# A change to a kernel

A Trainium2 kernel in raw Bass. Each change is traced through the code before it is run; then its result is given, and at the end why.

## The inputs

From the reference program:

~~~python
D_MODEL = 1024
BATCH = 1
SEQ = 2048
DEPTH = 1
N_MIXERS = 2
NORM_EPS = 1e-6
GLA_HEADS = 4
GLA_DK = D_MODEL // 2
GLA_DV = D_MODEL
GLA_DK_HEAD = GLA_DK // GLA_HEADS
GLA_DV_HEAD = GLA_DV // GLA_HEADS
GLA_RANK = 16
GLA_TAU = 16.0
GLA_CHUNK = 64
GLA_IN = 2 * GLA_DK + GLA_DV + GLA_RANK + GLA_DV
DSW_HEADS = 16
DSW_HEAD_DIM = D_MODEL // DSW_HEADS
DSW_WIDTH = DSW_HEADS * DSW_HEAD_DIM
DSW_GROUPS = ((128, 1), (512, 4), (2048, 16))
N_GROUPS = len(DSW_GROUPS)
DSW_IN = N_GROUPS * 3 * DSW_WIDTH + DSW_WIDTH
REL_BUCKETS = 32
REL_MAX_DIST = 2048
CTX_LEN = 256
GRID_W = 64
D_MIX = D_MODEL
D_ATTN = D_MIX // 2
D_CONV = D_MIX - D_ATTN
HEAD_DIM = 64
N_Q_HEADS = D_ATTN // HEAD_DIM
N_KV_HEADS = 2
GROUP = N_Q_HEADS // N_KV_HEADS
ROPE_AXIS_DIM = HEAD_DIM // 2
ROPE_THETA = 10000.0
Q_BLOCK = 128
CONV_WIDTH = 31
CONV_PAD = (CONV_WIDTH - 1) // 2
EPS = 1e-6
Q_LO, Q_HI = 0, D_ATTN
K_LO, K_HI = Q_HI, Q_HI + N_KV_HEADS * HEAD_DIM
D_IN = ZC_HI
def setup_inputs(seed=0):
    out = dict(first_inputs(seed))
    for name, value in second_inputs(seed + 1).items():
        if name != "x":
            out[name + "_2"] = value
    return out
def setup_inputs(seed=0):
    import zlib
    import numpy as np
    out = dict(_drawn_inputs(seed))
    spreads = {}
    factors = {'ctx_2': 8.0,
     'b_mod_2': 4.063,
     'norm_w_2': 3.521,
     'q_norm_w_2': 8.0,
     'k_norm_w_2': 8.0,
     'conv_b_2': 8.0,
     'conv_ln_w_2': 4.416,
     'conv_ln_b_2': 8.0,
     'b_pw_2': 8.0}
    for name, (base, spread) in spreads.items():
        noise = np.random.default_rng([zlib.crc32(name.encode()), seed]).standard_normal(out[name].shape)
        drawn = base * np.exp(spread * noise) if base else spread * noise
        out[name] = __import__('jax').numpy.asarray(drawn.astype(out[name].dtype))
    for name, factor in factors.items():
        out[name] = (out[name] * factor).astype(out[name].dtype)
    return out
~~~

## The kernel

This version passes the check below. Parts that the changes do not touch are left out, as marked.

~~~python
from contextlib import ExitStack
import numpy as np
import concourse.bass as bass
from concourse import mybir
F32 = mybir.dt.float32
F32R = mybir.dt.float32r
U32 = mybir.dt.uint32
ALU = mybir.AluOpType
ACT = mybir.ActivationFunctionType
AX_X = mybir.AxisListType.X
ds = bass.ds
P = 128
SEQ, D = 2048, 1024
KT = D // P
# ... lines 15 to 18 left out
UP = 1
GLA_H, GLA_DK, GLA_DV, RANK, CHUNK = 4, 128, 256, 16, 64
# ... lines 21 to 27 left out
GROUPS, GROUP_GAP = 4, 32
GROUP_ROWS = GROUP_GAP * (GROUPS - 1) + 2
# ... lines 30 to 41 left out
def pools(nc, ctx, phase):
    def sb(name, shape, dt=F32):
        return ctx.enter_context(nc.sbuf_tensor(f"{phase}_{name}", shape, dt))
    def ps(name, shape, dt=F32):
        return ctx.enter_context(nc.psum_tensor(f"{phase}_{name}", shape, dt))
    made = []
    starters = (nc.sync, nc.scalar, nc.vector, nc.gpsimd, nc.tensor)
    def sem(name):
        made.append(nc.alloc_semaphore(f"{phase}_{name}"))
        starters[len(made) % len(starters)].sem_inc(made[-1], UP)
        return made[-1]
    ctx.callback(lambda: clear(nc, made))
    return sb, ps, sem
def modulation(nc, d, keep):
    with ExitStack() as ctx:
        sb, ps, sem = pools(nc, ctx, "mod")
        SLOTS, WC = 4, 512
        NS = 3 * D // WC
        vrows = sb("vrows", [P, P])
        ctan = sb("ctan", [P, 24])
        wslab = [sb(f"wslab{s}", [P, KT, WC]) for s in range(SLOTS)]
        ps_cols = ps("ps_cols", [P, P])
        rows = sb("rows", [GROUP_ROWS, 3 * D])
        bank = [ps(f"bank{i}", [P, WC]) for i in range(2)]
        ps_mod = ps("ps_mod", [P, 24])
        ps_sum = ps("ps_sum", [P, TB])
        square, root, step_t, total, mean = (sb(n, s) for n, s in (
            ("square", [P, 2, TB]), ("root", [P, TB]), ("step_t", [P, TB]), ("total", [P, TB]), ("mean", [P, TB])))
        ones = keep["ones"]
        rows_clear, rows_landed, consts_landed = sem("rows_clear"), sem("rows_landed"), sem("consts_landed")
        parts_clear, group_sum_landed = sem("parts_clear"), sem("group_sum_landed")
# ... lines 73 to 85 stand in the diff
        nc.all_engine_barrier()
        with nc.Block() as block:
            @block.sync
            def _(sp):
                for n in range(NS):
                    if n >= SLOTS:
# ... lines 92 to 98 stand in the diff
                    sp.dma_start(keep["w_raw"][n][:], w_in[:, :, P * n:P * (n + 1)]).then_inc(keep["w_landed"][n], 16)
                sp.dma_start(keep["glr_raw"][:], w_in[:, :, GLA_VEND:GLA_VEND + RANK]).then_inc(keep["consts"], 16)
                for name, src in (("sel", "sel"), ("reset", "reset"), ("w_alpha", "gla_w_alpha")):
                    sp.dma_start(keep[name][:], d[src]).then_inc(keep["consts"], 16)
            @block.scalar
            def _(act):
                act.dma_start(ident[:], d["ident"]).then_inc(consts_landed, 16)
                act.dma_start(group_sum[:], d["group_sum"]).then_inc(group_sum_landed, 16)
                act.dma_start(ones[:], d["ones"]).then_inc(ones_landed, 16)
# ... lines 108 to 117 left out
                act.wait_ge(parts_clear, UP + 1)
                def square_x(chunks):
                    act.wait_ge(x_landed, UP + 16)
                    for c in chunks:
                        if c >= 2:
                            act.wait_ge(x_added, UP + max(c - 2, 1))
# ... lines 124 to 141 stand in the diff
            @block.tensor
            def _(pe):
# ... lines 144 to 150 stand in the diff
                        pe.wait_ge(row_copied, UP + GROUPS * (n - 1))
                    for k in range(KT):
                        g = k % GROUPS
# ... lines 154 to 167 stand in the diff
                dve.memset(vrows[:], 0.0).then_inc(rows_clear, 1)
                dve.wait_ge(cols_made, UP + 1)
                dve.tensor_copy(cols[:], ps_cols[:]).then_inc(cols_copied, 1)
                dve.wait_ge(tanh_made, UP + 1)
                dve.wait_ge(cols_copied, UP + 1)
# ... lines 173 to 176 left out
                for c in range(1, KT):
                    dve.wait_ge(x_squared, UP + c + 1)
                    if c > 1:
                        dve.wait_ge(x_added, UP + c - 1)
                    dve.tensor_tensor(total[:], square[:, 0, :] if c == 1 else total[:], square[:, c % 2, :], ALU.add).then_inc(x_added, 1)
                dve.wait_ge(x_summed, UP + 1)
                dve.tensor_scalar(mean[:], ps_sum[:], 1.0 / D, EPS, ALU.mult, ALU.add).then_inc(x_mean, 1)
# ... lines 184 to 197 stand in the diff
    dve.scalar_tensor_tensor(t, t, -0.5, y, ALU.mult, ALU.mult).then_inc(step, 1)
    dve.wait_ge(step, UP + n + 2)
    dve.scalar_tensor_tensor(y, t, 1.5, y, ALU.add, ALU.mult).then_inc(step, 2)
SMALL_STEPS = 14
def small_rsqrt(dve, y, v, t, step, n):
# ... lines 203 to 208 left out
def gla_block(nc, d, keep):
# ... lines 210 to 218 left out
    with ExitStack() as ctx:
        sb, ps, sem = pools(nc, ctx, "gla")
        cols, modv, gains, ident = keep["cols"], keep["modv"], keep["gains"], keep["ident"]
# ... lines 222 to 224 left out
        a_hi, a_lo = keep["a_hi"], keep["a_lo"]
        xr = keep["xr"]
# ... lines 227 to 236 left out
        glr_raw, w_alpha, sel, reset, ones = (keep[n] for n in ("glr_raw", "w_alpha", "sel", "reset", "ones"))
        glr_hi = sb("glr_hi", [P, KT, RANK], F32R)
# ... lines 239 to 244 left out
        on = sb("on", [P, D])
        ost = sb("ost", [P, 4, GLA_H])
        G = [ps(f"bank_g{i}", [P, TB]) for i in range(2)]
        T = [ps(f"bank_t{i}", [P, TB]) for i in range(2)]
        A = ps("bank_a", [P, TB])
        KV = ps("bank_kv", [P, TB])
        O = ps("bank_o", [P, 2, TB])
        def kv_at(h, c):
# ... lines 253 to 260 stand in the diff
        pair_landed = [sem(f"pair_landed{s}") for s in range(3)]
        w_kept = [sem(f"w_kept{s}") for s in range(3)]
        w2_rounded, w2_rest, w2_kept = sem("w2_rounded"), sem("w2_rest"), sem("w2_kept")
        w_rounded, w_rest, proj, proj_out = sem("w_rounded"), sem("w_rest"), sem("proj"), sem("proj_out")
        glr_done, glr_copied, z, zc, zstep, la, scan = (
            sem(n) for n in ("glr_done", "glr_copied", "z", "zc", "zstep", "la", "scan"))
# ... lines 267 to 281 left out
        WC = TB
        NS = 3 * D // WC
        csil, group_sum = keep["csil"], keep["group_sum"]
        wslab = (v_tok[:].rearrange("p t n -> p (t n)").rearrange("p (k n) -> p k n", k=KT), o_t)
        mod_row = [on[0:GROUP_ROWS, WC * i:WC * (i + 1)] for i in range(2)]
        mod_bank, mod_at = T[1], O[:, 0, 0:6 * KT].rearrange("p (j v) -> p j v", v=2)
        slab_landed = [sem(f"slab_landed{i}") for i in range(2)]
        rows_clear, slab_used, row_copied, row_turned, mod_step = (
            sem(n) for n in ("rows_clear", "slab_used", "row_copied", "row_turned", "mod_step"))
# ... lines 291 to 294 left out
        u_of = {part: d[part].rearrange("(c p) t -> p c t", p=P) for part in ("u_hi", "u_lo")}
        def tok(t):
            return slice(P * t, P * (t + 1))
        nc.all_engine_barrier()
        with nc.Block() as block:
            @block.sync
            def _(sp):
# ... lines 302 to 307 left out
                def keep_split(n):
                    sp.wait_ge(w_rest, UP + n + 1)
                    for part, tile in (("w1_hi", w_hi[n % 3]), ("w1_lo", w_lo[n % 3])):
                        sp.dma_start(d[part][n], tile[:].rearrange("p k n -> p (k n)").bitcast(F32)).then_inc(w_kept[n % 3], 16)
                def load_pair(n):
# ... lines 313 to 318 left out
                    for part, tile in (("w1_hi", w_hi[n % 3]), ("w1_lo", w_lo[n % 3])):
                        sp.dma_start(tile[:].rearrange("p k n -> p (k n)").bitcast(F32), d[part][j]).then_inc(pair_landed[n % 3], 16)
# ... lines 321 to 327 left out
                def keep_later(m):
                    sp.wait_ge(w2_rest, UP + m + 1)
                    for part, tile in (("w2_hi", w2_hi), ("w2_lo", w2_lo)):
                        sp.dma_start(d[part][m], tile[:].rearrange("p k n -> p (k n)").bitcast(F32)).then_inc(w2_kept, 16)
# ... lines 332 to 336 left out
                def store_u(b):
                    sp.wait_ge(u_lo_made, UP + b * 8 + 8)
                    for part, src in (("u_hi", o_t), ("u_lo", xr)):
                        sp.dma_start(u_of[part][:, :, ds(b * TB, TB)], src[:]).then_inc(u_stored, 16)
                def load_early_pair(n):
                    for part, tile in (("w2_hi", keep["w_hi"][n]), ("w2_lo", keep["w_lo"][n])):
                        sp.dma_start(tile[:].rearrange("p k n -> p (k n)").bitcast(F32), d[part][n]).then_inc(pair_early[n], 16)
                def load_early_u():
                    for half in range(2):
                        chunks = slice(4 * half, 4 * half + 4)
                        for part, dst in (("u_hi", a_hi), ("u_lo", a_lo)):
                            sp.dma_start(dst[:, chunks, :].bitcast(F32), u_of[part][:, chunks, 0:TB]).then_inc(u_early[half], 16)
# ... lines 349 to 351 left out
                for b in range(NB):
                    for j in range(NW):
# ... lines 354 to 365 left out
                        if 0 <= c < KT:
                            sp.wait_ge(x1, UP + b * 8 + max(c - 1, 0))
                            sp.dma_start(xrc[:, c % 2, :], x_t[:, c, b * TB:(b + 1) * TB]).then_inc(xr_landed[c % 2], 16)
                            if c in (1, 2) and b + 1 < NB:
                                half = slice(4 * (c - 1), 4 * c)
                                sp.wait_ge(y_lo, UP + b * 8 + 4 * c)
                                sp.dma_start(xr[:, half, :], x_t[:, half, (b + 1) * TB:(b + 2) * TB]).then_inc(x_landed[c - 1], 16)
# ... lines 373 to 389 left out
            def _(pool):
                pool.memset(att[:], 0.0).then_inc(cleared, 1)
                pool.memset(s_in[:, 0, :, :], 0.0).then_inc(cleared, 1)
                def later_rest(b, j):
                    m = later_tile(b, j)
                    if m is not None:
                        pool.wait_ge(w2_rounded, UP + m + 1)
                        pool.tensor_tensor(w2_lo[:], w_raw[m % 2][:], w2_hi[:].bitcast(F32), ALU.subtract).then_inc(w2_rest, 1)
                def ahead(n):
                    later_rest(n // NW, n % NW)
                    if n + 1 < NW:
                        pool.wait_ge(w_rounded, UP + n + 2)
                        pool.tensor_tensor(w_lo[(n + 1) % 3][:], w_raw[(n + 1) % 2][:], w_hi[(n + 1) % 3][:].bitcast(F32),
                                           ALU.subtract).then_inc(w_rest, 1)
# ... lines 404 to 429 left out
            def _(pe):
                def gemm(group, s, banks=G, first_wait=None, between=None):
# ... lines 432 to 437 left out
                    for k in range(KT):
# ... lines 439 to 442 left out
                        for n, (w, a) in enumerate(((hi, a_hi), (hi, a_lo), (lo, a_hi))):
# ... lines 444 to 446 left out
                def sum_squares_of_x(b):
                    pe.wait_ge(x_added, UP + b * (KT - 1))
                    pe.matmul(O[:, 1, :], ones[:], eb[:, 2, :], start=True, stop=True).then_inc(x_summed, 1)
# ... lines 450 to 452 left out
                def sum_squares_of_h(b):
                    pe.wait_ge(u_added, UP + (b + 1) * (KT - 1))
                    pe.wait_ge(tv, UP + b + 1)
                    pe.matmul(O[:, 0, :], ones[:], xr[:, 2, :], start=True, stop=True).then_inc(u_sum, 1)
                def modulate(n):
                    pe.wait_ge(slab_landed[n % 2], UP + 16 * (n // 2) + 16)
                    pe.wait_ge(row_copied, UP + GROUPS * n)
                    for k in range(KT):
                        g = k % GROUPS
                        last = pe.matmul(mod_bank[GROUP_GAP * g:GROUP_GAP * g + 2, :], csil[:].rearrange("p (v k) -> p k v", k=KT)[:, k, 1:3],
                                         wslab[n % 2][:, k, :], start=(k < GROUPS), stop=(k >= KT - GROUPS))
                    last.then_inc(slab_used, 1)
                def turn_row(n):
                    pe.wait_ge(row_copied, UP + GROUPS * (n + 1))
                    for i in range(WC // P):
                        last = pe.matmul(mod_at[:, 4 * n + i, :], mod_row[n % 2][:, P * i:P * (i + 1)], group_sum[:], start=True, stop=True)
# ... lines 469 to 482 left out
                def unit(b, t):
                    u = b * PER + t
                    def kv_of(h):
                        for c in range(2):
                            half = slice(64 * c, 64 * c + 64)
# ... lines 488 to 494 left out
                    def across(h):
                        pe.wait_ge(smid, UP + u * 4 + h + 1)
                        for c, state in ((0, s_in[:, t % 2, h, :]), (1, s_mid[:, h, :])):
                            half = slice(CHUNK * c, CHUNK * (c + 1))
# ... lines 499 to 520 left out
                pe.wait_ge(consts, UP + 64)
                pe.wait_ge(cleared, UP + 2)
                pe.wait_ge(glr_split, UP + 2)
                for b in range(0, NB):
                    pe.wait_ge(ot_copied, UP + b * 8)
                    for k in range(KT):
                        pe.wait_ge(h_lo, UP + b * 8 + k + 1)
                        for n, (w, a) in enumerate(((glr_hi, a_hi), (glr_hi, a_lo), (glr_lo, a_hi))):
# ... lines 529 to 531 left out
                    for g in range(0, 2):
                        for s in range(4):
                            pe.wait_ge(proj_out, UP + b * 16 + g * 4 + s)
# ... lines 535 to 538 left out
                            if b == 0 and 1 <= j <= NS:
                                turn_row(j - 1)
                            if b == 0 and j < NS:
# ... lines 542 to 545 left out
                    for h, bank in enumerate((O[:, 0, :], O[:, 1, :], A[:], KV[:])):
                        pe.matmul(bank, w_alpha[:, tok(h)], glr_t[:], start=True, stop=True).then_inc(z, 1)
                    def transpose_v(j):
                        pe.wait_ge(proj_out, UP + b * 16 + 8 + j + 2)
# ... lines 550 to 553 left out
                    for j in range(8):
                        pe.wait_ge(proj_out, UP + b * 16 + 8 + j)
# ... lines 556 to 562 left out
                    for t in range(PER):
                        unit(b, t)
                        for i in range(2):
                            r = 2 * t + i
                            if r < 2:
                                pe.wait_ge(proj_out, UP + b * 16 + 17)
# ... lines 569 to 583 left out
            def _(act):
                def round_next(group, s):
                    n = group * 4 + s + 1
                    if n < NW:
# ... lines 588 to 591 left out
                        act.activation(w_hi[n % 3][:], w_raw[n % 2][:], ACT.Copy).then_inc(w_rounded, 1)
                    m = later_tile((n - 1) // NW, (n - 1) % NW)
                    if m is not None:
                        act.wait_ge(w_landed[m % 2], UP + 16 * (NW // 2) + 16 * (m // 2) + 16)
                        act.wait_ge(w2_kept, UP + 32 * m)
                        act.activation(w2_hi[:], w_raw[m % 2][:], ACT.Copy).then_inc(w2_rounded, 1)
                def squares_of_x(b, half):
                    act.wait_ge(x_landed[half], UP + 16 * b)
                    for c in range(4 * half, 4 * half + 4):
                        if c >= 2:
                            act.wait_ge(x_added, UP + (b - 1) * (KT - 1) + max(c - 2, 1))
                        act.activation(tmp[:, 2 + c % 2, :], xr[:, c, :], ACT.Square).then_inc(x_sq, 1)
                def root_of_x(b):
                    act.wait_ge(x_mean, UP + b)
                    act.activation(eb[:, 1, :], eb[:, 0, :], ACT.Ln).then_inc(x_ln, 1)
# ... lines 607 to 614 stand in the diff
                    act.wait_ge(tv, UP + b + 1)
                    act.activation(eb[:, 1, :], eb[:, 0, :], ACT.Ln).then_inc(tln, 1)
                    act.wait_ge(tln, UP + b + 1)
                    act.activation(eb[:, 1, :], eb[:, 1, :], ACT.Exp, scale=-0.5).then_inc(trs0, 1)
                def square_h1(b, c):
                    act.wait_ge(h1, UP + b * 8 + c + 1)
                    act.wait_ge(h_lo, UP + (b + 2) * 8)
                    if c >= 2:
                        act.wait_ge(u_added, UP + b * (KT - 1) + max(c - 2, 1))
                    act.activation(xr[:, c % 2, :], o_t[:, c, :], ACT.Square).then_inc(u_sq, 1)
# ... lines 625 to 629 left out
                def round_u(b, c):
                    act.wait_ge(h1_stored, UP + b * 16 + 16)
                    act.wait_ge(u_scaled, UP + b * 8 + c + 1)
                    act.activation(o_t[:, c, :].bitcast(F32R), xr[:, c, :], ACT.Identity, bias=modv[:, 1, c:c + 1]).then_inc(u_hi_made, 1)
# ... lines 634 to 641 left out
                        act.activation(tmp[:, n, :].rearrange("p (h i) -> p h i", h=4), src, ACT.Exp, scale=scale).then_inc(exps, 1)
                    ends = zb[:, :, tok(t)].rearrange("p h (c i) -> p h c i", c=2)[:, :, :, CHUNK - 1]
                    act.activation(dec[:], ends, ACT.Exp, scale=1 / 16).then_inc(exps, 1)
                def load_slab(n):
                    act.dma_start(wslab[n % 2][:] if n % 2 else wslab[0], d["w_mod_2"].rearrange("(k p) n -> p k n", p=P)[:, :, WC * n:WC * (n + 1)]
# ... lines 647 to 658 stand in the diff
                    for j in range(8):
                        round_next(b * 8 + j // 4, j % 4)
                        act.wait_ge(proj, UP + b * NW + j + 1)
                        act.activation(qk[:, j // 4, j % 4, :], G[j % 2][:], ACT.Copy,
                                       scale=float(GLA_DK) ** -0.5 if j < 4 else 1.0).then_inc(proj_out, 1)
                        if b == 0 and 1 <= j < NS - 1:
                            act.wait_ge(slab_used, UP + j)
# ... lines 666 to 678 left out
                    for h, bank in enumerate((O[:, 0, :], O[:, 1, :], A[:], KV[:])):
                        act.wait_ge(z, UP + b * 4 + h + 1)
                        act.activation(zb[:, h, :], bank, ACT.Identity, bias=cols[:, at0 + h:at0 + h + 1]).then_inc(zc, 1)
                    for j in range(8):
# ... lines 683 to 688 left out
                        act.activation(tmp[:, 4 + j % 2, :], G[j % 2][:], ACT.Copy).then_inc(proj_out, 1)
# ... lines 690 to 696 left out
                        if j == 2:
                            act.wait_ge(zstep, UP + b * 3 + 2)
                            act.activation(eb[:], eb[:], ACT.Ln, bias=1.0).then_inc(zstep, 1)
                    def copy_kdt(t):
                        act.wait_ge(kd_done, UP + b * PER + t + 1)
                        act.activation(kdt[:].rearrange("p h i -> p (h i)"), KV[:], ACT.Copy).then_inc(kdt_copied, 1)
                    copy_kdt(0)
                    for t in range(PER):
# ... lines 705 to 713 left out
                        for h in range(GLA_H):
                            act.activation(on[:, GLA_DV * h:GLA_DV * (h + 1)], O[:, h // 2, GLA_DV * (h % 2):GLA_DV * (h % 2 + 1)],
                                           ACT.Copy, scale=ost[:, 2, h:h + 1]).then_inc(on_done, 1)
                        if t + 1 < PER:
                            decays(b, t + 1)
                        for i in range(2):
                            r = 2 * t + i
                            if i == 1:
                                round_next(b * 8 + 4 + t // 2, 2 * (t % 2) + 1)
                                act.wait_ge(u_stored, UP + b * 32)
                                for half in range(2):
                                    act.wait_ge(ot, UP + u * 2 + half + 1)
                                    act.activation(o_t[:, 4 * half:4 * half + 4, tok(t)], T[half][:].rearrange("p (c i) -> p c i", c=4),
                                                   ACT.Copy).then_inc(ot_copied, 1)
# ... lines 728 to 734 left out
                    for c in range(KT):
                        act.wait_ge(y_done, UP + b * 8 + c + 1)
                        act.activation(a_hi[:, c, :], xr[:, c, :], ACT.Copy).then_inc(y_hi, 1)
# ... lines 738 to 750 left out
                    if b + 1 < NB:
                        for c in range(KT):
                            round_h(b + 1, c)
                        square_x1(KT - 1)
            @block.vector
            def _(dve):
                def add_squares_of_x(b, chunks):
                    for c in chunks:
                        dve.wait_ge(x_sq, UP + (b - 1) * 8 + c + 1)
                        if c == 1:
                            dve.wait_ge(exps, UP + b * PER * 5)
                        else:
                            dve.wait_ge(x_added, UP + (b - 1) * (KT - 1) + c - 1)
                        dve.tensor_tensor(eb[:, 2, :], tmp[:, 2, :] if c == 1 else eb[:, 2, :], tmp[:, 2 + c % 2, :], ALU.add).then_inc(x_added, 1)
                def mean_of_x(b):
                    dve.wait_ge(x_summed, UP + b)
                    dve.tensor_scalar(eb[:, 0, :], O[:, 1, :], 1.0 / D, EPS, ALU.mult, ALU.add).then_inc(x_mean, 1)
                def newton_of_x(b):
                    dve.wait_ge(x_rs0, UP + b)
                    newton_rsqrt(dve, eb[:, 1, :], eb[:, 0, :], eb[:, 2, :], x_step, (b - 1) * 4)
                    dve.wait_ge(x_step, UP + b * 4)
                def scale_x(b, chunks):
                    for c in chunks:
                        dve.scalar_tensor_tensor(xr[:, c, :], xr[:, c, :], gains[:, 0, c:c + 1], eb[:, 1, :], ALU.mult, ALU.mult).then_inc(x_scaled, 1)
                def split_h(b):
                    for c in range(KT):
                        dve.wait_ge(h_hi, UP + b * 8 + c + 1)
                        dve.scalar_tensor_tensor(a_lo[:, c, :], xr[:, c, :], modv[:, 0, c:c + 1], a_hi[:, c, :].bitcast(F32),
                                                 ALU.add, ALU.subtract).then_inc(h_lo, 1)
# ... lines 780 to 788 left out
                def add_h1_squares(b, c):
# ... lines 790 to 792 left out
                    dve.tensor_tensor(xr[:, 2, :], xr[:, 0, :] if c == 1 else xr[:, 2, :], xr[:, c % 2, :], ALU.add).then_inc(u_added, 1)
                def split_u(b):
# ... lines 795 to 800 left out
                    newton_rsqrt(dve, u_root, u_mean, xr[:, 3, :], u_step, b * 4)
                    dve.wait_ge(u_step, UP + b * 4 + 4)
                    def rest_of_u(c):
                        dve.wait_ge(u_hi_made, UP + b * 8 + c + 1)
                        dve.scalar_tensor_tensor(xr[:, c, :].bitcast(F32R), xr[:, c, :], modv[:, 1, c:c + 1], o_t[:, c, :],
                                                 ALU.add, ALU.subtract).then_inc(u_lo_made, 1)
                    for c in range(KT):
                        dve.scalar_tensor_tensor(xr[:, c, :], o_t[:, c, :], gains[:, 1, c:c + 1], u_root, ALU.mult, ALU.mult).then_inc(u_scaled, 1)
# ... lines 809 to 811 left out
                def logdiffs(b, t):
# ... lines 813 to 819 left out
                    dve.tensor_tensor(d1, bt, mid, ALU.subtract).then_inc(dif, 1)
                    dve.tensor_tensor(d2, end, bt, ALU.subtract).then_inc(dif, 1)
# ... lines 822 to 824 left out
                    dve.wait_ge(exps, UP + u * 5 + 3)
                    dve.wait_ge(o_done, UP + u * 4)
                    dve.tensor_tensor(qe[:], qk[:, 0, :, tok(t)], e1, ALU.mult).then_inc(qs_dve, 1)
                    dve.tensor_tensor(qb[:], qk[:, 0, :, tok(t)], e3, ALU.mult).then_inc(qs_dve, 1)
                dve.wait_ge(proj_out, UP + 1)
                dve.tensor_tensor(glr_lo[:], glr_raw[:], glr_hi[:].bitcast(F32), ALU.subtract).then_inc(glr_split, 1)
# ... lines 831 to 837 stand in the diff
                    dve.wait_ge(row_turned, UP + max(n - 1, 0))
                    for g in range(GROUPS):
                        part = slice(GROUP_GAP * g, GROUP_GAP * g + 2)
                        dve.tensor_copy(mod_row[n % 2][part, :], mod_bank[part, :]).then_inc(row_copied, 1)
                for n in range(NS):
                    copy_row(n)
                dve.wait_ge(row_turned, UP + NS)
                for v in range(1, 3):
                    dve.tensor_tensor(modv[:, v, :], mod_at[:, :, v - 1], col("b_mod_2"), ALU.add).then_inc(mod_step, 1)
                dve.wait_ge(mod_step, UP + 2)
                for v in range(1, 3):
                    dve.scalar_tensor_tensor(gains[:, v, :], modv[:, v, 8:16], 1.0, col("norm_w_2"), ALU.add, ALU.mult).then_inc(mod_step, 1)
                dve.wait_ge(mod_step, UP + 4)
                for b in range(0, NB):
# ... lines 852 to 854 left out
                    for j in range(8):
# ... lines 856 to 859 left out
                        if j == 2:
                            dve.wait_ge(zstep, UP + b * 3 + 3)
                            dve.scalar_tensor_tensor(eb[:], zb[:], 0.0, eb[:], ALU.min, ALU.subtract).then_inc(la, 1)
# ... lines 863 to 875 left out
                    def gate_y(c):
                        dve.scalar_tensor_tensor(xr[:, c, :], xr[:, c, :], keep["half_gn"][:, c % 2:c % 2 + 1], o_t[:, c, :],
                                                 ALU.mult, ALU.mult).then_inc(y_done, 1)
                    mask_scores(0)
                    for t in range(PER):
# ... lines 881 to 898 left out
                        for i in range(2):
# ... lines 900 to 910 left out
                            dve.scalar_tensor_tensor(xr[:, r, :], tmp[:, 4 + r % 2, :], 1.0, G[r % 2][:], ALU.add, ALU.mult).then_inc(r_done, 1)
                    def rest_of_y(c):
                        dve.wait_ge(y_hi, UP + b * 8 + c + 1)
                        dve.tensor_tensor(a_lo[:, c, :], xr[:, c, :], a_hi[:, c, :].bitcast(F32), ALU.subtract).then_inc(y_lo, 1)
# ... lines 915 to 926 left out
                    def add_x(c):
                        dve.wait_ge(proj, UP + b * NW + NPROJ + c + 1)
                        dve.wait_ge(xr_landed[c % 2], UP + b * 64 + 16 * (c // 2) + 16)
                        dve.scalar_tensor_tensor(o_t[:, c, :], G[c % 2][:], modv[:, 0, 16 + c:17 + c], xrc[:, c % 2, :],
# ... lines 931 to 946 left out
                    if b + 1 < NB:
                        split_h(b + 1)
# ... lines 949 to 953 left out
HD, NQH, NKV = 64, 8, 2
# ... lines 955 to 958 left out
def projections(nc, d, keep):
# ... lines 960 to 976 left out
    with ExitStack() as ctx:
        sb, ps, sem = pools(nc, ctx, "proj")
        cols, modv, gains, ident = keep["cols"], keep["modv"], keep["gains"], keep["ident"]
        u_hi, u_lo = [keep["a_hi"], sb("u_hi1", [P, KT, TB], F32R)], [keep["a_lo"], sb("u_lo1", [P, KT, TB], F32R)]
# ... lines 981 to 1003 left out
        consts, cleared, conv_w_turned, conv_w_done = (sem(n) for n in ("consts", "cleared", "conv_w_turned", "conv_w_done"))
# ... lines 1005 to 1035 left out
        ones_landed = sem("ones_landed")
        x_landed, x_sq, x_ms, x_ln, x_rs0, x_step, x_n, x_t, x_u, x_hi, x_lo = (
            sem(n) for n in ("x_landed", "x_sq", "x_ms", "x_ln", "x_rs0", "x_step", "x_n", "x_t", "x_u", "x_hi", "x_lo"))
# ... lines 1039 to 1053 left out
        with nc.Block() as block:
            @block.sync
            def _(sp):
                for i in range(NC):
                    sp.dma_start(x_ctx[:, i, :, :], d["ctx_2"][P * i:P * (i + 1), :].rearrange("p (h n) -> p h n", h=2)).then_inc(x_landed, 16)
                sp.dma_start(head_ones[:], d["head_ones"]).then_inc(ones_landed, 16)
                for dst, src in ((head_sum[:], "head_sum"), (spread_raw, "head_spread"), (ones[:], "ones"), (conv_rows, "conv_w_2")):
                    sp.dma_start(dst, d[src]).then_inc(consts, 16)
                def load_u(b):
                    for part, dst in (("u_hi", u_hi), ("u_lo", u_lo)):
                        sp.dma_start(dst[b % 2][:].bitcast(F32), d[part].rearrange("(c p) t -> p c t", p=P)[:, :, b * TB:(b + 1) * TB]
# ... lines 1065 to 1155 left out
            def _(pe):
                def turn_conv_w():
                    pe.wait_ge(consts, UP + 64)
# ... lines 1159 to 1174 left out
                def project_ctx(hi, lo, bank, done):
                    for k in range(KT):
                        pe.wait_ge(x_lo, UP + k + 1)
                        for n, (w, u) in enumerate(((hi, u_ctx_hi), (hi, u_ctx_lo), (lo, u_ctx_hi))):
                            last = pe.matmul(bank[:, 0:CTX], w[:, k, :], u[:, k, :], start=(k == 0 and n == 0),
                                             stop=(k == KT - 1 and n == 2))
                    last.then_inc(done, 1)
                def sum_ctx():
                    pe.wait_ge(ones_landed, UP + 16)
# ... lines 1184 to 1249 left out
            def _(act):
# ... lines 1251 to 1259 left out
                def load_pair(n):
                    j = n % NW
                    for part, tile in (("w2_hi", w_hi[n % RING]), ("w2_lo", w_lo[n % RING])):
                        act.dma_start(tile[:].rearrange("p k n -> p (k n)").bitcast(F32), d[part][j]).then_inc(pair_landed[n % RING], 16)
                def shift_ctx(c):
# ... lines 1265 to 1267 left out
                    act.activation(u_ctx[:, c % 2, 0:CTX], (BV, BQ)[c % 2][:, 0:CTX], ACT.Identity, bias=modv[:, 2, c:c + 1],
                                   scale=gains[:, 2, c:c + 1]).then_inc(x_u, 1)
                act.activation(spare[:], ident[:, 0:1], ACT.Copy).then_inc(evac, 1)
                act.wait_ge(cleared, UP + 3)
                act.wait_ge(x_landed, UP + 16 * NC)
                for i in range(NC):
                    if i:
                        act.wait_ge(x_sq, UP + i)
                    act.activation(zout[:], x_ctx[:, i, :, :], ACT.Square, accum_out=x_st[:, 0, i:i + 1]).then_inc(x_sq, 1)
                act.wait_ge(consts, UP + 64)
                act.activation(head_spread[:].rearrange("p a b -> p (a b)"), spread_raw, ACT.Copy).then_inc(spread_ready, 1)
# ... lines 1279 to 1481 left out
def attention(nc, d, keep):
# ... lines 1483 to 1495 left out
    with ExitStack() as ctx:
        sb, ps, sem = pools(nc, ctx, "att")
# ... lines 1498 to 1567 left out
        with nc.Block() as block:
# ... lines 1569 to 1639 left out
            def _(pe):
                def piece(i, s, g, p):
                    qt, n = PIECES[p]
                    width = min(TB, KEYS - TB * n)
                    rows = slice(HD * (p % 2), HD * (p % 2 + 1))
# ... lines 1645 to 1720 left out
            def _(act):
# ... lines 1722 to 1724 left out
                def round_q(i, s):
# ... lines 1726 to 1729 left out
                    act.activation(q_c[s][:], q_raw[s][:], ACT.Copy).then_inc(q_hi_done, 1)
                def read_row(i, s):
                    act.wait_ge(row_done, UP + i + 1)
                    act.activation(q_b[s][HD:HD + 1, :], M[0][HD:HD + 1, :], ACT.Copy).then_inc(row_read, 1)
                def finish(i, s):
                    act.wait_ge(pv_done, UP + (i + 1) * NPR)
                    need(act, o_done, i)
                    act.activation(o_hi[:], O[HD:P, :], ACT.Copy).then_inc(o_hi_done, 1)
                def round_w(n):
                    act.wait_ge(w_landed[n % 2], UP + 16 * (n // 2) + 16)
                    if n < 2:
                        act.activation(wp_hi[:, 2 * n:2 * n + 2, :], w_raw[n % 2].rearrange("p (k n) -> p k n", k=2), ACT.Copy,
                                       scale=0.5).then_inc(w_hi_done, 1)
                    else:
                        act.activation(wo_hi[:, n - 2, :], w_raw[n % 2], ACT.Copy).then_inc(w_hi_done, 1)
# ... lines 1745 to 1756 left out
                def tanh_y(k):
                    act.wait_ge(normed, UP + k + 1)
                    act.activation(tanhs[k], y[:, k, :], ACT.Tanh, scale=0.5, bias=half_lnb[:, k:k + 1]).then_inc(tanh_done, 1)
                def round_y(k):
                    act.wait_ge(swished, UP + k + 1)
                    act.activation(c_hi[:, k, :], y[:, k, :], ACT.Copy).then_inc(c_hi_done, 1)
                def body(i, s, g, before, after):
                    for kt in range(NKT):
# ... lines 1765 to 1782 left out
                        if kt == 3 and at_step(i, 1):
                            at0 = VROWS["conv_ln_b_2"][0]
                            act.activation(half_lnb[:], cols[:, at0:at0 + NC], ACT.Copy, scale=0.5).then_inc(lnb_done, 1)
# ... lines 1786 to 1794 left out
                act.wait_ge(ones_landed, UP + 16)
                for g in range(NKV):
                    act.activation(k_b[g][HD:HD + 1, :], ones[HD:HD + 1, 0:1].broadcast_to([1, KEYS]), ACT.Copy, scale=-1.0).then_inc(ones_row, 1)
# ... lines 1798 to 1810 left out
            def _(dve):
                def split_q(i, s):
                    dve.wait_ge(q_hi_done, UP + i + 1)
                    need(dve, s_done, (i - 1) * NKT)
                    dve.tensor_tensor(q_a[s][HD:P, :], q_raw[s][HD:P, :], q_c[s][HD:P, :].bitcast(F32), ALU.subtract).then_inc(q_lo_done, 1)
# ... lines 1816 to 1848 left out
                def rest_wp(n):
                    dve.wait_ge(w_hi_done, UP + n + 1)
                    dve.scalar_tensor_tensor(wp_lo[:, 2 * n:2 * n + 2, :], w_raw[n % 2].rearrange("p (k n) -> p k n", k=2), 0.5,
                                             wp_hi[:, 2 * n:2 * n + 2, :].bitcast(F32), ALU.mult, ALU.subtract).then_inc(wp_lo_done, 1)
# ... lines 1853 to 1885 left out
                def rest_y(k):
                    dve.wait_ge(c_hi_done, UP + k + 1)
                    dve.tensor_tensor(c_lo[:, k, :], y[:, k, :], c_hi[:, k, :].bitcast(F32), ALU.subtract).then_inc(c_lo_done, 1)
# ... lines 1889 to 1941 left out
def output(nc, d, keep):
    NC = 4
    TILES = NC + KT
    with ExitStack() as ctx:
        sb, ps, sem = pools(nc, ctx, "out")
        cols, modv, ident = keep["cols"], keep["modv"], keep["ident"]
# ... lines 1948 to 1964 left out
        (biased, mean_sum, centred, squared, var_sum, var_done, ln_done, rs0_done, rs_step, normed, tanh_done, shifted, swished, c_hi_done,
         c_lo_done, y_added, sq_added, y_landed, w_hi_done, w_lo_done, wp_lo_done, lnb_done, ones_landed) = (
# ... lines 1967 to 1975 left out
        with nc.Block() as block:
# ... lines 1977 to 2006 left out
            def _(pe):
                def sums(b, bank, ready, src, done):
                    pe.wait_ge(ready, UP + (b + 1) * (NC - 1))
                    pe.matmul(bank[:], ones[:], src, start=True, stop=True).then_inc(done, 1)
                def product(b, n, kts, w_hi, w_lo, cols_of, a_hi, a_lo, ready):
# ... lines 2012 to 2017 left out
                    for k in range(kts):
                        pe.wait_ge(ready, UP + b * kts + k + 1)
                        for i, (w, a) in enumerate(((w_hi, a_hi), (w_hi, a_lo), (w_lo, a_hi))):
# ... lines 2021 to 2025 left out
                with pe.Fori(0, NB) as b:
                    for j in range(NC):
                        product(b, j, NC, wp_hi, wp_lo, slice(P * j, P * (j + 1)), c_hi, c_lo, c_lo_done)
                    for c in range(KT):
                        product(b, NC + c, KT, wo_hi, wo_lo, slice(P * c, P * (c + 1)), f_hi, f_lo, f_lo_done)
# ... lines 2031 to 2035 left out
            def _(act):
# ... lines 2037 to 2049 left out
                def tanh_y(b):
                    for k in range(NC):
                        act.wait_ge(normed, UP + 4 * b + k + 1)
                        act.wait_ge(swished, UP + 4 * b + k)
                        act.activation(th[:], y[:, k, :], ACT.Tanh, scale=0.5, bias=half_lnb[:, k:k + 1]).then_inc(tanh_done, 1)
                def round_y(b):
                    if not isinstance(b, int):
                        act.wait_ge(prod, UP + TILES * b - KT)
                    for k in range(NC):
                        act.wait_ge(swished, UP + 4 * b + k + 1)
                        act.activation(c_hi[:, k, :], y[:, k, :], ACT.Copy).then_inc(c_hi_done, 1)
                with act.Fori(0, NB) as b:
                    act.wait_ge(prod, UP + TILES * b)
                    for k in range(KT):
                        act.wait_ge(gated, UP + 8 * b + k + 1)
                        act.activation(f_hi[:, k, :], z[:, k, :], ACT.Copy).then_inc(f_hi_done, 1)
# ... lines 2066 to 2075 left out
            def _(dve):
# ... lines 2077 to 2112 left out
                def rest_y(b):
                    for k in range(NC):
                        dve.wait_ge(c_hi_done, UP + 4 * b + k + 1)
                        dve.tensor_tensor(c_lo[:, k, :], y[:, k, :], c_hi[:, k, :].bitcast(F32), ALU.subtract).then_inc(c_lo_done, 1)
                def rest_f(b, k):
                    dve.wait_ge(f_hi_done, UP + 8 * b + k + 1)
                    dve.tensor_tensor(f_lo[:, k, :], z[:, k, :], f_hi[:, k, :].bitcast(F32), ALU.subtract).then_inc(f_lo_done, 1)
                dve.tensor_scalar(half_gate[:], modv[:, 1, 16:24], 0.5, None, ALU.mult).then_inc(gate_halved, 1)
# ... lines 2121 to 2154 left out
def mixing_and_projections(nc, d, keep):
    with ExitStack() as ctx:
        sb, _, sem = pools(nc, ctx, "mid")
        keep = dict(keep, a_hi=sb("a_hi", [P, KT, TB], F32R), a_lo=sb("a_lo", [P, KT, TB], F32R), x1=sb("x1", [P, KT, TB]),
                    w_hi=[sb(f"w_hi{s}", [P, KT, P], F32R) for s in range(4)],
                    w_lo=[sb(f"w_lo{s}", [P, KT, P], F32R) for s in range(4)],
                    u_early=[sem(f"u_early{h}") for h in range(2)], pair_early=[sem(f"pair_early{s}") for s in range(4)])
        with ExitStack() as first:
            sb, _, sem = pools(nc, first, "first")
            early = dict(keep, xr=sb("xr", [P, 8, TB]), w_raw=[sb(f"w_raw{s}", [P, KT, P]) for s in range(2)],
# ... lines 2165 to 2170 stand in the diff
        projections(nc, d, keep)
def attention_and_output(nc, d, keep):
    with ExitStack() as ctx:
        sb, _, sem = pools(nc, ctx, "end")
        k_a0, k_b0 = sb("k_a0", [P, KEYS], F32R), sb("k_b0", [P, KEYS], F32R)
        keep = dict(keep, k_a0=k_a0, k_b0=k_b0, wo_hi=sb("wo_hi", [P, KT, D], F32R), wo_lo=sb("wo_lo", [P, KT, D], F32R),
# ... lines 2177 to 2182 left out
def program(nc, d, phases=PHASES):
    with ExitStack() as ctx:
        keep = {"ident": ctx.enter_context(nc.sbuf_tensor("ident_sb", [P, P], F32)),
                "cols": ctx.enter_context(nc.sbuf_tensor("cols", [P, P], F32)),
                "modv": ctx.enter_context(nc.sbuf_tensor("modv", [P, 3, 24], F32)),
                "gains": ctx.enter_context(nc.sbuf_tensor("gains", [P, 3, 8], F32)),
                "half_gn": ctx.enter_context(nc.sbuf_tensor("half_gn", [P, 2], F32))}
        for phase in phases:
            phase(nc, d, keep)
def shape_constants():
# ... lines 2193 to 2208 left out
    group_sum = np.zeros((GROUP_ROWS, 2), np.float32)
    for g in range(0, GROUP_ROWS, GROUP_GAP):
        group_sum[g, 0] = group_sum[g + 1, 1] = 1.0
    return {"ident": np.eye(P, dtype=np.float32), "group_sum": group_sum, "sel": sel, "reset": reset, "ones": np.ones((P, P), np.float32),
# ... lines 2213 to 2237 left out
~~~

## The check

Each version is built for the chip and then run in the instruction-level simulator with its race detector on. The run must end, and the outputs must be finite and agree with the reference within bounds. A version can fail by a data race, a semaphore race, a deadlock, NaN or inf, wrong values, a read of memory that it has not written, or a refusal by the build. The simulator fills memory that was never written with NaN and refuses most reads of bytes that still belong to an earlier tile. The race detector takes semaphore waits and drains, with what follows from them, as order. Queue order serves between TensorE's matmuls and transposes, except in the row-tile case below; on another engine it does not order a compute instruction's write after an earlier compute instruction's read, whatever the distance. It also counts as data races, when nothing orders them, two engines on one PSUM bank and 32-partition quadrant, reads included; two matmuls from different row tiles of one tiling mode into one bank and quadrant; and two Pool instructions in which different Q7 cores both read or both write the same 16 partitions, the cores being counted from each operand's start partition. A wait on an engine's compute instruction covers its earlier compute instructions. Most reads of SBUF or PSUM bytes last written under another tensor's name are refused, padding included.

## Change 1, to the kernel above

~~~diff
--- before.py
+++ after.py
@@ -73,13 +73,13 @@
         cols_made, cols_copied, tanh_made, silu_made = (
             sem("cols_made"), sem("cols_copied"), sem("tanh_made"), sem("silu_made"))
         slab_landed = [sem(f"slab_landed{s}") for s in range(SLOTS)]
-        slab_used, row_copied = sem("slab_used"), sem("row_copied")
+        slab_used, row_copied, last_copied = sem("slab_used"), sem("row_copied"), sem("last_copied")
         mods_made, mod_step = sem("mods_made"), sem("mod_step")
-        x_landed, ones_landed, x_squared, x_added, x_summed, x_mean, x_ln, x_rs0, x_step, x_scaled = (
-            sem(n) for n in ("x_landed", "ones_landed", "x_squared", "x_added", "x_summed", "x_mean", "x_ln", "x_rs0", "x_step", "x_scaled"))
+        x_landed, ones_landed, x_squared, x_added, x_summed, x_mean, x_ln, x_rs0, x_step, x_normed, x_scaled = (
+            sem(n) for n in ("x_landed", "ones_landed", "x_squared", "x_added", "x_summed", "x_mean", "x_ln", "x_rs0", "x_step", "x_normed", "x_scaled"))
         cols, modv, gains, ident = keep["cols"], keep["modv"], keep["gains"], keep["ident"]
         csil, group_sum = keep["csil"], keep["group_sum"]
-        xr = keep["xr"]
+        xr, a_hi, a_lo, h_hi, h_lo = (keep[n] for n in ("xr", "a_hi", "a_lo", "h_hi", "h_lo"))
         def col(name):
             at, n = VROWS[name]
             return cols[:, at:at + n]
@@ -92,7 +92,7 @@
                         sp.wait_ge(slab_used, UP + n - SLOTS + 1)
                     sp.dma_start(wslab[n % SLOTS][:], d["ada_w"].rearrange("(k p) n -> p k n", p=P)[:, :, WC * n:WC * (n + 1)]
                                  ).then_inc(slab_landed[n % SLOTS], 16)
-                    if n == 1:
+                    if n == 0:
                         sp.dma_start(xr[:], d["x_t"].rearrange("(c p) t -> p c t", p=P)[:, :, 0:TB]).then_inc(x_landed, 16)
                 w_in = d["gla_w_in"].rearrange("(k p) n -> p k n", p=P)
                 for n in range(2):
@@ -124,18 +124,21 @@
                         act.activation(square[:, c % 2, :], xr[:, c, :], ACT.Square).then_inc(x_squared, 1)
                 for n in range(NS):
                     act.wait_ge(slab_used, UP + n + 1)
-                    for g in range(GROUPS):
+                    for g in range(GROUPS if n < NS - 1 else GROUPS // 2):
                         part = slice(GROUP_GAP * g, GROUP_GAP * g + 1)
                         act.activation(rows[part, WC * n:WC * (n + 1)], bank[n % 2][part, :], ACT.Copy).then_inc(row_copied, 1)
+                    if n == 0:
+                        square_x(range(0, 4))
+                    if n == 1:
+                        square_x(range(4, KT))
                     if n == 2:
-                        square_x(range(0, 4))
-                    if n == 3:
-                        square_x(range(4, KT))
-                    if n == 4:
                         act.wait_ge(x_mean, UP + 1)
                         act.activation(root[:], mean[:], ACT.Ln).then_inc(x_ln, 1)
                         act.wait_ge(x_ln, UP + 1)
                         act.activation(root[:], root[:], ACT.Exp, scale=-0.5).then_inc(x_rs0, 1)
+                for c in range(KT):
+                    act.wait_ge(x_scaled, UP + c + 1)
+                    act.activation(a_hi[:, c, :], xr[:, c, :], ACT.Identity, bias=modv[:, 0, c:c + 1]).then_inc(h_hi, 1)
             @block.gpsimd
             def _(pool):
                 pool.memset(rows[:], 0.0).then_inc(parts_clear, 1)
@@ -144,7 +147,14 @@
                 pe.wait_ge(consts_landed, UP + 16)
                 pe.wait_ge(rows_landed, UP + 16 * (len(VROWS) + 2))
                 pe.transpose(ps_cols[:], vrows[:], ident[:]).then_inc(cols_made, 1)
+                def turn_rows(n):
+                    pe.wait_ge(row_copied, UP + GROUPS * (n + 1) - (GROUPS // 2 if n == NS - 1 else 0))
+                    if n == NS - 1:
+                        pe.wait_ge(last_copied, UP + GROUPS // 2)
+                    for j in range(KT // 2 * n, KT // 2 * (n + 1)):
+                        pe.matmul(ps_mod[:, j:j + 1], rows[:, P * j:P * (j + 1)], group_sum[:, 0:1], start=True, stop=True)
                 pe.wait_ge(silu_made, UP + 1)
+                pe.wait_ge(group_sum_landed, UP + 16)
                 for n in range(NS):
                     pe.wait_ge(slab_landed[n % SLOTS], UP + 16 * (n // SLOTS) + 16)
                     if n >= 2:
@@ -154,14 +164,13 @@
                         last = pe.matmul(bank[n % 2][GROUP_GAP * g:GROUP_GAP * g + 1, :], csil[:, k:k + 1], wslab[n % SLOTS][:, k, :],
                                          start=(k < GROUPS), stop=(k >= KT - GROUPS))
                     last.then_inc(slab_used, 1)
-                    if n == 4:
+                    if n:
+                        turn_rows(n - 1)
+                    if n == 2:
                         pe.wait_ge(ones_landed, UP + 16)
                         pe.wait_ge(x_added, UP + KT - 1)
                         pe.matmul(ps_sum[:], ones[:], total[:], start=True, stop=True).then_inc(x_summed, 1)
-                pe.wait_ge(group_sum_landed, UP + 16)
-                pe.wait_ge(row_copied, UP + GROUPS * NS)
-                for j in range(3 * KT):
-                    pe.matmul(ps_mod[:, j:j + 1], rows[:, P * j:P * (j + 1)], group_sum[:, 0:1], start=True, stop=True)
+                turn_rows(NS - 1)
                 pe.drain().then_inc(mods_made, 1)
             @block.vector
             def _(dve):
@@ -184,14 +193,29 @@
                 dve.wait_ge(x_rs0, UP + 1)
                 newton_rsqrt(dve, root[:], mean[:], step_t[:], x_step, 0)
                 dve.wait_ge(x_step, UP + 4)
+                for c in range(KT):
+                    dve.tensor_tensor(xr[:, c, :], xr[:, c, :], root[:], ALU.mult).then_inc(x_normed, 1)
+                dve.wait_ge(slab_used, UP + NS)
+                for g in range(GROUPS // 2, GROUPS):
+                    part = slice(GROUP_GAP * g, GROUP_GAP * g + 1)
+                    dve.tensor_copy(rows[part, WC * (NS - 1):WC * NS], bank[(NS - 1) % 2][part, :]).then_inc(last_copied, 1)
                 dve.wait_ge(mods_made, UP + 1)
                 dve.tensor_tensor(modv[:, 0, :], ps_mod[:], col("ada_b"), ALU.add).then_inc(mod_step, 1)
                 dve.wait_ge(mod_step, UP + 3)
                 dve.scalar_tensor_tensor(gains[:, 0, :], modv[:, 0, 8:16], 1.0, col("norm_g"), ALU.add, ALU.mult).then_inc(mod_step, 1)
                 dve.wait_ge(mod_step, UP + 4)
+                def rest_h(c):
+                    dve.wait_ge(h_hi, UP + c + 1)
+                    dve.scalar_tensor_tensor(a_lo[:, c, :], xr[:, c, :], modv[:, 0, c:c + 1], a_hi[:, c, :].bitcast(F32), ALU.add, ALU.subtract
+                                             ).then_inc(h_lo, 1)
                 for c in range(KT):
-                    dve.scalar_tensor_tensor(xr[:, c, :], xr[:, c, :], gains[:, 0, c:c + 1], root[:], ALU.mult, ALU.mult).then_inc(x_scaled, 1)
-                dve.wait_ge(x_scaled, UP + KT)
+                    dve.wait_ge(x_normed, UP + c + 1)
+                    dve.tensor_scalar(xr[:, c, :], xr[:, c, :], gains[:, 0, c:c + 1], None, ALU.mult).then_inc(x_scaled, 1)
+                    if c >= 2:
+                        rest_h(c - 2)
+                rest_h(KT - 2)
+                rest_h(KT - 1)
+                dve.wait_ge(h_lo, UP + KT)
 def newton_rsqrt(dve, y, v, t, step, n):
     dve.tensor_tensor(t, v, y, ALU.mult).then_inc(step, 1)
     dve.wait_ge(step, UP + n + 1)
@@ -253,8 +277,9 @@
             return ((KV, T[1]), (A, T[0]))[h // 2][c][:, GLA_DV * (h % 2):GLA_DV * (h % 2 + 1)]
         scores_seen = sem("scores_seen")
         consts, glr_split, cleared = keep["consts"], sem("glr_split"), sem("cleared")
-        x_sq, x_added, x_summed, x_mean, x_ln, x_rs0, x_step, x_scaled, h_hi, h_lo = (
-            sem(n) for n in ("x_sq", "x_added", "x_summed", "x_mean", "x_ln", "x_rs0", "x_step", "x_scaled", "h_hi", "h_lo"))
+        x_sq, x_added, x_summed, x_mean, x_ln, x_rs0, x_step, x_scaled = (
+            sem(n) for n in ("x_sq", "x_added", "x_summed", "x_mean", "x_ln", "x_rs0", "x_step", "x_scaled"))
+        h_hi, h_lo = keep["h_hi"], keep["h_lo"]
         x_landed = [sem(f"x_landed{i}") for i in range(2)]
         xr_landed = [sem(f"xr_landed{i}") for i in range(2)]
         w_landed = keep["w_landed"]
@@ -607,8 +632,7 @@
                     act.wait_ge(x_ln, UP + b)
                     act.activation(eb[:, 1, :], eb[:, 1, :], ACT.Exp, scale=-0.5).then_inc(x_rs0, 1)
                 def round_h(b, c):
-                    if b:
-                        act.wait_ge(x_scaled, UP + (b - 1) * 8 + c + 1)
+                    act.wait_ge(x_scaled, UP + (b - 1) * 8 + c + 1)
                     act.wait_ge(proj, UP + b * NW)
                     act.activation(a_hi[:, c, :], xr[:, c, :], ACT.Identity, bias=modv[:, 0, c:c + 1]).then_inc(h_hi, 1)
                 def rsqrt_x1(b):
@@ -647,12 +671,10 @@
                                   ).then_inc(slab_landed[n % 2], 16)
                 for n in range(2):
                     load_slab(n)
+                act.wait_ge(consts, UP + 64)
+                act.activation(glr_hi[:], glr_raw[:], ACT.Copy).then_inc(proj_out, 1)
                 act.wait_ge(w_landed[0], UP + 16)
                 act.activation(w_hi[0][:], w_raw[0][:], ACT.Copy).then_inc(w_rounded, 1)
-                act.wait_ge(consts, UP + 64)
-                act.activation(glr_hi[:], glr_raw[:], ACT.Copy).then_inc(proj_out, 1)
-                for c in range(KT):
-                    round_h(0, c)
                 for b in range(0, NB):
                     act.wait_ge(glr_done, UP + b + 1)
                     act.activation(glr_t[:], T[0][0:RANK, :], ACT.Copy).then_inc(glr_copied, 1)
@@ -831,7 +853,6 @@
                 dve.memset(on[:], 0.0).then_inc(glr_split, 1)
                 dve.memset(ost[:, 0, 0:1], 0.0).then_inc(v_copied, 1)
                 dve.wait_ge(cleared, UP + 2)
-                split_h(0)
                 def copy_row(n):
                     dve.wait_ge(slab_used, UP + n + 1)
                     dve.wait_ge(glr_split, UP + 2)
@@ -2165,6 +2186,7 @@
                          glr_raw=sb("glr_raw", [P, KT, RANK]), w_alpha=sb("w_alpha", [RANK, GLA_H * GLA_DK]), sel=sb("sel", [P, P], U32),
                          reset=sb("reset", [P, TB]), ones=sb("ones", [P, P]), csil=sb("csil", [P, 24]),
                          group_sum=sb("group_sum", [GROUP_ROWS, 2]), consts=sem("consts"),
+                         h_hi=sem("h_hi"), h_lo=sem("h_lo"),
                          w_landed=[sem(f"w_landed{s}") for s in range(2)])
             modulation(nc, d, early)
             gla_block(nc, d, early)
~~~

### Trace

1. Hunks in order.
- Modulation semaphores: `last_copied` and `x_normed` added; `a_hi, a_lo, h_hi, h_lo` are taken from `keep`.
- SP: the `xr` load moves from after slab 1 to after slab 0.
- ACT: the last slab copies 2 groups instead of 4; squares move to n=0 and n=1, Ln/Exp to n=2; a new loop writes `a_hi` and increments `h_hi`.
- PE: `turn_rows` spreads the `ps_mod` matmuls over the slabs; the `group_sum_landed` wait is earlier; the `ps_sum` matmul is at n=2.
- DVE: `xr*root` early, two row copies of the last slab, then `xr*gains`, `rest_h` into `a_lo`, final wait on `h_lo`.
- gla: `h_hi`/`h_lo` come from `keep`; `round_h` loses `if b`; `round_h(0, c)` and `split_h(0)` are removed; `glr_hi` is now produced before `w_hi[0]`.
- `first`: `h_hi` and `h_lo` are created.

2. Row counts. NS = 3·1024/512 = 6. ACT increments `row_copied` by 4 for n=0..4 (20) and by 2 for n=5 (22). PE at n=2 waits UP+4, at n=5 UP+16. `turn_rows(0)` waits UP+4, `turn_rows(4)` UP+20, `turn_rows(5)` UP+24-2 = UP+22 plus `last_copied` UP+2. All are reachable and exact. Columns `4n..4n+3` times 128 start at 512n, matching `WC * n`; each column of `ps_mod` is written once, 24 in all.

3. Does PE stall against ACT? At n=1 PE issues slab 1, increments `slab_used` to 2, then waits for row 0, which ACT copied after `slab_used` 1. ACT then squares c=0..3, where c=2,3 wait `x_added` 1; DVE gives that after `x_squared` 2. At n=1 ACT copies slab 1 first, then c=4..7 wait `x_added` 2..5, each given by DVE after its own `x_squared`. At n=2 PE increments `slab_used` to 3 before `turn_rows(1)` (row 8, present), then waits `x_added` 7. ACT at n=2 copies its rows, then waits `x_mean`, which follows `x_summed`. PE at n=4 needs row 12, copied before that wait. The x load on SP has only slab 0 ahead of it and no semaphore wait. No cycle appears.

4. `square` reuse: c=3 writes slot 1 after `x_added` 1 (reader c=1); c=4 writes slot 0 after `x_added` 2; c=7 writes slot 1 after `x_added` 5. Closed by `UP + max(c - 2, 1)`.

5. Last slab, shared bank. `bank[1]` is read by ACT at partitions 0 and 32 and by DVE at 64 and 96. Can that be a PSUM conflict? The Trainium skill's PSUM page states that different quadrants of one bank may be accessed together, and here the quadrants are 0,1 against 2,3. PE's writes to `bank[1]` are covered by `dve.wait_ge(slab_used, UP + NS)`, the increment on the final matmul. Later PE work writes `ps_mod`, a different tensor. A bank shared by `ps_mod` and the 2 KiB `bank` or `ps_sum` tensors would make one of those cross a bank boundary, so they are separate. Both operands of the DVE copies start in the same quadrant.

6. Does DVE's write to `rows` follow Pool's memset? DVE has no `parts_clear` wait. The chain is `slab_used` 6 from PE, whose n=5 matmuls follow `row_copied` 16 from ACT, which waited `parts_clear` first. It closes through implied order. PE reads rows 64 and 96 of the last columns only after `last_copied`; `turn_rows(4)` reads other columns.

7. `ps_mod` matmuls use 98 contraction rows from partition 0; unused rows hold Pool's zeros. Each has `start=True, stop=True`, so nothing accumulates, and the slab groups are finished and in other banks. `group_sum` is awaited before the loop. DVE reads `ps_mod` after `pe.drain().then_inc(mods_made, 1)`.

8. `xr` on DVE. The first multiply overwrites bytes ACT squared; `x_rs0` 1 comes from ACT after all eight squares, and DVE waited for it. `root` is finished: `newton_rsqrt` ends with increment 2, total 4, and `x_step` UP+4 is awaited. The second pass waits `x_normed` c+1, then scales in place by a `[P,1]` fp32 pointer with second scalar `None`, the form that `half_gate` also uses. `gains` is covered by `mod_step` UP+4. Product order differs only in rounding.

9. ACT's `a_hi` waits `x_scaled` c+1; `modv[:, 0, :]` was written on DVE earlier and so is covered. `rest_h(c)` waits `h_hi` c+1, which follows ACT's `x_scaled` c+1, hence DVE's own write of `xr[c]` is finished before it is read back. At c=2 `rest_h(0)` waits `h_hi` 1, and ACT needs only `x_scaled` 1, already issued. The last calls are `rest_h(6)` and `rest_h(7)`. ACT reaches the loop after n=5, which depends on PE alone. No deadlock. Input `xr` and `a_hi` start at partition 0; the F32R outputs match those of `round_h` and `split_h`.

10. Phase end. `h_lo` UP+8 orders all of DVE's `rest_h` work; `h_hi` 8 orders ACT, including its `x_scaled` waits; `mods_made` orders PE and its `last_copied` wait. The body of `clear` is left out. The new semaphores have all their increments and waits behind DVE's last wait, so a clear after the block meets nothing pending from them.

11. Kept semaphores. `h_hi`, `h_lo` are made before modulation's barrier, with their UP start, and belong to `first`, so modulation's exit does not clear them. They enter gla at UP+8. PE for b=0 waits `h_lo` UP+1..UP+8, already met; `split_h(1)` waits `h_hi` UP+9 onward, as `round_h(1, c)` supplies. Only ACT increments one and DVE the other. `early` contains `a_hi` and `a_lo` through `dict(keep, ...)`, so the tensor names are the same ones gla reads.

12. `round_h` without `if b`: would b=0 wait UP-8+c+1? The printed remaining call is `round_h(b + 1, c)`, so b≥1 waits UP+1 onward.

13. What did the removed blocks order? `split_h(0)` let DVE and PE know that ACT had finished `w_hi[0]` and `glr_hi`. `glr_hi`: DVE waits `proj_out` UP+1, still the first increment, and PE waits `glr_split` UP+2. `consts` is still behind `proj_out` 1 for DVE. `w_hi[0]`: PE's gemm waits are left out; it also needs `w_lo[0]`, which Pool computes from `w_hi[0]`, so a wait for that remainder implies the rounding. The unseen wait stays a small risk. Moving `consts` first cannot block: its four DMAs were queued in modulation. `xr`, `a_hi` and `a_lo` uses of modulation precede gla's `nc.all_engine_barrier()` and are complete by step 10.

14. No tile is added, and the semaphore total in gla is unchanged by the move.

15. Weighing: no fault was met. The riskiest new access is DVE's copy of half the last slab into `rows` beside ACT's half; it is closed by the quadrant split, `slab_used` UP+6 and `last_copied` UP+2. The residual risk is PE's hidden wait for `w_hi[0]`. The forecast is that the version passes.

Verdict before the run: it passes the check (chance of passing: 88 in 100).

### Result

The version passed the check. It also gave the right result on a Trainium2 chip.

## Why change 1 passed

A near version failed with a semaphore race:

~~~text
SemaphoreRace: DVE (I-359) increments semaphore 125:mod_row_copied from 21 to 22 and is not ordered after PE (I-300)'s wait for it >= 21, which can be met by Activation (I-185) (incremented it to 18), Activation (I-186) (incremented it to 19), Activation (I-187) (incremented it to 20), Activation (I-188) (incremented it to 21) and also by Activation (I-185) (incremented it to 18), Activation (I-186) (incremented it to 19), Activation (I-187) (incremented it to 20) and this update: on hardware the wait may pass after either.
~~~

From that version to this one:

~~~diff
--- before.py
+++ after.py
@@ -74,5 +74,5 @@
             sem("cols_made"), sem("cols_copied"), sem("tanh_made"), sem("silu_made"))
         slab_landed = [sem(f"slab_landed{s}") for s in range(SLOTS)]
-        slab_used, row_copied = sem("slab_used"), sem("row_copied")
+        slab_used, row_copied, last_copied = sem("slab_used"), sem("row_copied"), sem("last_copied")
         mods_made, mod_step = sem("mods_made"), sem("mod_step")
         x_landed, ones_landed, x_squared, x_added, x_summed, x_mean, x_ln, x_rs0, x_step, x_normed, x_scaled = (
@@ -149,5 +149,7 @@
                 pe.transpose(ps_cols[:], vrows[:], ident[:]).then_inc(cols_made, 1)
                 def turn_rows(n):
-                    pe.wait_ge(row_copied, UP + GROUPS * (n + 1))
+                    pe.wait_ge(row_copied, UP + GROUPS * (n + 1) - (GROUPS // 2 if n == NS - 1 else 0))
+                    if n == NS - 1:
+                        pe.wait_ge(last_copied, UP + GROUPS // 2)
                     for j in range(KT // 2 * n, KT // 2 * (n + 1)):
                         pe.matmul(ps_mod[:, j:j + 1], rows[:, P * j:P * (j + 1)], group_sum[:, 0:1], start=True, stop=True)
@@ -197,5 +199,5 @@
                 for g in range(GROUPS // 2, GROUPS):
                     part = slice(GROUP_GAP * g, GROUP_GAP * g + 1)
-                    dve.tensor_copy(rows[part, WC * (NS - 1):WC * NS], bank[(NS - 1) % 2][part, :]).then_inc(row_copied, 1)
+                    dve.tensor_copy(rows[part, WC * (NS - 1):WC * NS], bank[(NS - 1) % 2][part, :]).then_inc(last_copied, 1)
                 dve.wait_ge(mods_made, UP + 1)
                 dve.tensor_tensor(modv[:, 0, :], ps_mod[:], col("ada_b"), ALU.add).then_inc(mod_step, 1)
~~~

The easiest place to break was counting the last slab's row copies, now shared between ACT and DVE. In the near version both engines incremented `row_copied`. PE's flagged wait for at least 21 is `turn_rows(4)`: UP + 4·5 = 21, meant to be met by ACT's four copies of slab 4 (18, 19, 20, 21).

DVE's copies wait only for `slab_used` UP + 6. PE posts that increment with slab 5's last matmul, before it calls `turn_rows(n - 1)`. Nothing therefore orders DVE's increment after PE's wait, and nothing orders it after ACT's four copies of slab 4 either, since PE's slab 5 matmuls wait only for `row_copied` UP + 16: three ACT increments plus DVE's one also reach 21, and PE could read slab 4's fourth row before it is copied. The message states the rule: a wait must not be open to different sets of increments.

In this version DVE increments `last_copied`. Every `row_copied` increment is ACT's: 20 for the first five slabs and 2 for the last. `turn_rows(5)` waits for UP + 22 there and for `pe.wait_ge(last_copied, UP + GROUPS // 2)`, so each count has one source. The data split is sound too: ACT reads quadrants 0 and 1 of the bank, DVE 2 and 3, which the PSUM page of the Trainium skill allows.

The trace in hindsight. The forecast was right. Steps 2 and 5 decided most of it: exact counts with ACT's 22 kept apart from DVE's 2, and the quadrant split. Step 2 checked only that the waits are reachable and their counts exact; it never asked whether DVE could stand in for an ACT increment, the risk the near version shows.

Step 8 is false in "the form that `half_gate` also uses": that line passes the immediate `0.5`, not a `[P,1]` pointer.

Step 13 rested on left-out lines for PE's gemm wait and for Pool computing `w_lo[0]`. Step 10 left the body of `clear` unseen. The pass settles those doubts for the check, and the chip gave the right result.

To carry over. When part of a counted job moves to a second engine, check for every wait on that counter, the earlier ones too, whether the new engine's increment can arrive before the wait and replace one it was meant to count; a separate semaphore removed that here.
